# A change to a kernel

A Trainium2 kernel in raw Bass. Each change is traced through the code before it is run; then its result is given, and at the end why.

## The inputs

From the reference program:

~~~python
D_MODEL = 1024
BATCH = 1
SEQ = 2048
DEPTH = 1
CHUNK = 64
Q_BLOCK = 128
EPS = 1e-6
MLA_HEADS = 8
MLA_NOPE = 64
MLA_ROPE = 32
MLA_V = 64
MLA_QK = MLA_NOPE + MLA_ROPE
Q_LORA = 768
KV_LORA = 256
ROPE_THETA = 10000.0
MLA_WIDTH = MLA_HEADS * MLA_V
HG_HEADS = 8
HG_DK = 64
HG_DV = 64
HG_KEY_WIDTH = HG_HEADS * HG_DK
HG_WIDTH = HG_HEADS * HG_DV
HG_BLOCK = 32
N_BRANCH = 2
IN_SPLITS = (Q_LORA, KV_LORA, MLA_ROPE, MLA_WIDTH,
             HG_KEY_WIDTH, HG_KEY_WIDTH, HG_WIDTH, HG_WIDTH,
             N_BRANCH * D_MODEL)
D_IN = sum(IN_SPLITS)
kernel_name = "hybrid_mla_hgrn2_gated_merge"
_drawn_inputs = setup_inputs
def setup_inputs(seed: int = 0) -> dict:
    key = jax.random.key(seed)
    ks = jax.random.split(key, 14)
    def nrm(k, shape, fan_in):
        return jax.random.normal(k, shape, jnp.float32) * (fan_in ** -0.5)
    def gain(k, shape):
        return 1.0 + 0.02 * jax.random.normal(k, shape, jnp.float32)
    return {
        "x": jax.random.normal(ks[0], (BATCH, SEQ, D_MODEL), jnp.float32),
        "g_pre": gain(ks[1], (DEPTH, D_MODEL)),
        "w_in": nrm(ks[2], (DEPTH, D_MODEL, D_IN), D_MODEL),
        "b_gate": 0.01 * jax.random.normal(ks[3], (DEPTH, N_BRANCH * D_MODEL), jnp.float32),
        "g_q": gain(ks[4], (DEPTH, Q_LORA)),
        "w_uq": nrm(ks[5], (DEPTH, Q_LORA, MLA_HEADS * MLA_QK), Q_LORA),
        "g_kv": gain(ks[6], (DEPTH, KV_LORA)),
        "w_ukv": nrm(ks[7], (DEPTH, KV_LORA, MLA_HEADS * (MLA_NOPE + MLA_V)), KV_LORA),
        "lb_logits": 0.1 * jax.random.normal(ks[8], (DEPTH + 1, HG_KEY_WIDTH), jnp.float32),
        "g_hgrn": gain(ks[9], (DEPTH, HG_DV)),
        "w_branch_a": nrm(ks[10], (DEPTH, MLA_WIDTH, D_MODEL), MLA_WIDTH),
        "w_branch_b": nrm(ks[11], (DEPTH, HG_WIDTH, D_MODEL), HG_WIDTH),
        "w_out": nrm(ks[12], (DEPTH, D_MODEL, D_MODEL), D_MODEL),
        "g_post": gain(ks[13], (DEPTH, D_MODEL)),
    }
def setup_inputs(seed=0):
    import zlib
    import numpy as np
    out = dict(_drawn_inputs(seed))
    spreads = {}
    factors = {'b_gate': 8.0, 'g_q': 8.0, 'g_kv': 8.0, 'g_hgrn': 3.768, 'g_post': 3.88}
    for name, (base, spread) in spreads.items():
        noise = np.random.default_rng([zlib.crc32(name.encode()), seed]).standard_normal(out[name].shape)
        drawn = base * np.exp(spread * noise) if base else spread * noise
        out[name] = __import__('jax').numpy.asarray(drawn.astype(out[name].dtype))
    for name, factor in factors.items():
        out[name] = (out[name] * factor).astype(out[name].dtype)
    return out
~~~

## The kernel

This version passes the check below. Parts that the changes do not touch are left out, as marked.

~~~python
import numpy as np
import concourse.bass as bass
from concourse import mybir
from contextlib import ExitStack
F32 = mybir.dt.float32
F32R = mybir.dt.float32r
ALU = mybir.AluOpType
ACT = mybir.ActivationFunctionType
AX = mybir.AxisListType
ds = bass.ds
P = 128
S = 2048
# ... lines 13 to 15 left out
BLK = 512
NB = S // BLK
TPB = BLK // P
EPS = 1e-6
HEADS = 8
NOPE, ROPE, VD = 64, 32, 64
QK = NOPE + ROPE
Q_LORA, KV_LORA = 768, 256
KQ, KKV = Q_LORA // P, KV_LORA // P
# ... lines 25 to 30 left out
PAIRS = HEADS // 2
# ... lines 32 to 42 left out
N_LORA = KQ + KKV
T_HQ = N_LORA
T_HF = T_HQ + KW
T_PE = T_HF + KW
# ... lines 47 to 49 left out
def three_products(pe, out, a, b, first, last):
    (a_hi, a_lo), (b_hi, b_lo) = a, b
    pe.matmul(out, a_hi, b_hi, start=first, stop=False)
    pe.matmul(out, a_hi, b_lo, start=False, stop=False)
    return pe.matmul(out, a_lo, b_hi, start=False, stop=last)
# ... lines 55 to 62 left out
        def sb(name, shape, dt=F32):
            return ctx.enter_context(nc.sbuf_tensor(name, shape, dt))
        def sem(name):
            sems.append(nc.alloc_semaphore(name))
            return sems[-1]
# ... lines 68 to 75 left out
        gain = sb("gain", [P, KD])
# ... lines 77 to 80 left out
        bank = ctx.enter_context(nc.psum_tensor("bankA", [P, 8, BLK], F32))
        const_in = sem("const_in")
# ... lines 83 to 86 left out
        std_ready = sem("std_ready")
# ... lines 88 to 94 left out
        w_ready = sem("w_ready")
# ... lines 96 to 98 left out
        stored = [sem(f"stored{i}") for i in range(4)]
# ... lines 100 to 390 left out
        def sb(name, shape, dt=F32):
            return ctx.enter_context(nc.sbuf_tensor("shared_" + name, shape, dt))
# ... lines 393 to 397 left out
        self.gain = sb("gain", [P, VD])
# ... lines 399 to 411 left out
def merge_logits_and_recurrence(nc, hT_hi, hT_lo, shared, w_in, projT, hgTok, oB):
# ... lines 413 to 418 left out
    with ExitStack() as ctx:
        def sb(name, shape, dt=F32):
            return ctx.enter_context(nc.sbuf_tensor("d_" + name, shape, dt))
        def sem(name):
            sems.append(nc.alloc_semaphore("d_" + name))
            return sems[-1]
# ... lines 425 to 446 left out
        ident, causal, bias, gain, lb, span = shared.ident, shared.causal, shared.bias, shared.gain, shared.lb, shared.span
        inside = sb("inside", [P, BLK], mybir.dt.bfloat16)
        eps = sb("eps", [P, 1])
        bank = ctx.enter_context(nc.psum_tensor("bankD", [P, 8, BLK], F32))
# ... lines 451 to 458 left out
        prod_done = sem("prod_done")
        logits_out = sem("logits_out")
        stored = [sem("stored0"), sem("stored1")]
# ... lines 462 to 465 left out
        k_ready = sem("k_ready")
# ... lines 467 to 512 left out
        with nc.Block() as block:
# ... lines 514 to 562 left out
                def split_weights(n):
                    for half in range(2):
                        ks = slice(half * KD // 2, (half + 1) * KD // 2)
                        pool.wait_ge(w_hi_done, n * 2 + (half + 1))
                        pool.tensor_tensor(w_lo[:, ks], w_raw[:, ks], w_hi[:, ks].bitcast(F32), ALU.subtract)\
                            .then_inc(w_split, 1)
# ... lines 569 to 669 left out
            def _(dve):
                dve.sem_inc(ki_lo, 1)
                def round_weights(n, half):
                    if half == 0:
                        dve.wait_ge(w_arrived, n * 16 + 16)
                        dve.wait_ge(half_used, n + 1)
                    else:
                        dve.wait_ge(prod_done, n * NB + NB)
                    ks = slice(half * KD // 2, (half + 1) * KD // 2)
                    dve.tensor_copy(w_hi[:, ks], w_raw[:, ks]).then_inc(w_hi_done, 1)
# ... lines 680 to 706 left out
                def unit(pair, blk, n, more):
# ... lines 708 to 752 left out
                    dve.tensor_tensor(o_lo[:], o_sum[:], o_sum[:], ALU.mult).then_inc(sq_ready, 1)
# ... lines 754 to 756 left out
                    dve.tensor_tensor(o_sum[:].rearrange("p h t n -> p (h t) n"), o_sum[:].rearrange("p h t n -> p (h t) n"),
                                      rms[:].unsqueeze(2).to_broadcast([P, 2 * TPB, VD]), ALU.mult).then_inc(normed, 1)
                    dve.wait_ge(normed, n + 1)
                    dve.wait_ge(o_stored, n * 16 + 16)
                    dve.tensor_tensor(o_out[:].rearrange("p t h n -> p h t n"), o_sum[:],
                                      gain[:].unsqueeze(1).unsqueeze(1).to_broadcast([P, 2, TPB, VD]), ALU.mult).then_inc(o_ready, 1)
# ... lines 763 to 774 left out
            def _(pe):
# ... lines 776 to 786 left out
                def turn_k(n):
                    pe.wait_ge(kd_ready, n + 1)
                    pe.wait_ge(o_sum_ready, n * 2 + 2)
                    for t in range(TPB):
                        cols = slice(t * P, (t + 1) * P)
                        last = pe.transpose(bank[:, B_TURN[0], cols], e[:, cols], ident[:])
                    last.then_inc(ket_turned, 1)
                def updates(n):
                    pe.wait_ge(ket_lo, n + 1)
                    pe.wait_ge(v_in, n * 16 + 16)
                    for t in range(TPB):
                        for i, (of_k, of_v) in enumerate(((0, slice(0, VD)), (0, slice(VD, 2 * VD)), (1, slice(0, VD)))):
                            for c in range(CPT):
                                rows = HALVES[c]
# ... lines 801 to 804 left out
                def within_blocks(n):
                    pe.wait_ge(a_lo, n * 2 + 2)
                    for t in range(TPB):
                        cols = slice(t * P, (t + 1) * P)
# ... lines 809 to 823 left out
                def turn_outputs(n, hh):
                    pe.wait_ge(o_fm_ready, n * 2 + (hh + 1))
                    for t in range(TPB):
                        cols = slice(t * P, (t + 1) * P)
                        last = pe.transpose(bank[:, B_TURN[hh], cols], o_fm[:, cols], ident[:])
                    last.then_inc(o_turned, 1)
                pe.sem_inc(prod_done, 4)
# ... lines 831 to 834 left out
                with pe.Fori(0, UNITS) as n:
                    for g in range(NB * KD):
# ... lines 837 to 853 left out
                        cols = slice(j * BLK, (j + 1) * BLK)
                        last = three_products(pe, bank[:, j % 2], (w_hi[:, k], w_lo[:, k]),
                                              (hT_hi[:, k, cols], hT_lo[:, k, cols]), k == 0, k == KD - 1)
                        if k == KD - 1:
                            last.then_inc(prod_done, 1)
                        elif j == NB - 1 and k == KD // 2 - 1:
                            last.then_inc(half_used, 1)
# ... lines 861 to 873 stand in the diff
    with ExitStack() as ctx:
        def sb(name, shape, dt=F32):
            return ctx.enter_context(nc.sbuf_tensor("b_" + name, shape, dt))
        def sem(name):
            sems.append(nc.alloc_semaphore("b_" + name))
            return sems[-1]
        c_hi = sb("c_hi", [P, 2, N_LORA, BLK], F32R)
        c_lo = sb("c_lo", [P, 2, N_LORA, BLK], F32R)
        wq_hi = sb("wq_hi", [P, KQ, X_END], F32R)
        wq_lo = sb("wq_lo", [P, KQ, X_END], F32R)
        wk_hi = sb("wk_hi", [P, KKV, W], F32R)
        wk_lo = sb("wk_lo", [P, KKV, W], F32R)
        wv_hi = sb("wv_hi", [P, KKV, W], F32R)
        wv_lo = sb("wv_lo", [P, KKV, W], F32R)
        wq_raw = sb("wq_raw", [P, KQ, HEADS * QK])
        wkv_raw = sb("wkv_raw", [P, KKV, HEADS * P])
        out = sb("out", [P, OUTS, 2, BLK], F32R)
        turned = sb("turned", [P, TURNED, BLK])
        cross = sb("cross", [P, 2, BLK])
        cos_sin = sb("cos_sin", [P, 2, BLK])
        cs_q = sb("cs_q", [P, 2, BLK])
# ... lines 895 to 903 stand in the diff
        eps = sb("eps", [P, 1])
        std = sb("std", [P, 2, TT])
        rstd = sb("rstd", [P, 2, TT])
        bank = ctx.enter_context(nc.psum_tensor("bankB", [P, 8, BLK], F32))
        const_in = sem("const_in")
        const_set = sem("const_set")
        wkv_in = sem("wkv_in")
        wq_in = sem("wq_in")
        w_hi_ready = sem("w_hi_ready")
        w_ready = sem("w_ready")
        c_in = [[sem(f"c_in{u}_{g}") for g in range(2)] for u in range(2)]
        cs_in = sem("cs_in")
        k_in = sem("k_in")
# ... lines 917 to 923 stand in the diff
        spread_done = sem("spread_done")
        rs_ready = sem("rs_ready")
        cs_ready = sem("cs_ready")
        prod_done = sem("prod_done")
        turned_ready = sem("turned_ready")
        cross_ready = sem("cross_ready")
        out_hi = sem("out_hi")
        out_lo = sem("out_lo")
        v_hi = sem("v_hi")
# ... lines 933 to 942 stand in the diff
        wq_v = wq_raw[:].rearrange("p k (h n) -> p k h n", n=QK)
        def per_head(ap, n):
            return ap.rearrange("p (h n) -> p h n", n=n)
        KV_PARTS = [(hi[:, k], lo[:, k], wkv_v[:, k, :, n0:n0 + NOPE], NOPE, KQ + k)
                    for hi, lo, n0 in ((wk_hi, wk_lo, 0), (wv_hi, wv_lo, NOPE)) for k in range(KKV)]
# ... lines 948 to 956 stand in the diff
                def load_c(blk, g):
                    first, end = TILES[g][0], TILES[g][-1] + 1
                    sp.dma_start(c_lo[:, blk % 2, first:end].bitcast(F32),
                                 projT[first:end, :, block_cols(blk)].rearrange("k p n -> p k n")).then_inc(c_in[blk % 2][g], 16)
                def load_cs(blk):
                    for part, row in ((0, NOPE), (1, QK + HALF_ROPE)):
# ... lines 963 to 1067 stand in the diff
                        if n >= 2:
# ... lines 1069 to 1126 stand in the diff
                def split_weights(m):
                    hi, lo, raw, n, k = W_PARTS[m]
# ... lines 1129 to 1175 stand in the diff
                    dve.wait_ge(prod_done, e1 + 1)
                    turn_free(u1)
                    dve.tensor_tensor(y1, x1, cs_q[:, 0], ALU.mult).then_inc(cross_ready, 1)
                    dve.tensor_tensor(cross[:, 1], x1, cs_q[:, 1], ALU.mult).then_inc(cross_ready, 1)
                    dve.wait_ge(prod_done, e2 + 1)
                    dve.tensor_tensor(cross[:, 0], x2, cs_q[:, 1], ALU.mult).then_inc(cross_ready, 1)
                    turn_free(u2)
                    dve.tensor_tensor(y2, x2, cs_q[:, 0], ALU.mult).then_inc(cross_ready, 1)
# ... lines 1184 to 1230 stand in the diff
                    for t in range(TPB):
                        at = blk * TPB + t
                        last = pe.matmul(bank[:, B_SPREAD, t * P:(t + 1) * P], rstd[:, g, at:at + 1].to_broadcast([P, P]), ident[:],
# ... lines 1234 to 1281 stand in the diff
def attention_schedule():
    def tiles(*blocks):
        return [(b, j) for b in blocks for j in range(TPB * (b + 1))]
    def dealt(some, n):
        return [some[i * len(some) // n:(i + 1) * len(some) // n] for i in range(n)]
    steps = [[LED + r, some, None, None] for r, some in enumerate(dealt(tiles(0, 1), TPB) + dealt(tiles(2), TPB))]
    steps += [[r, some, None, None] for r, some in enumerate(dealt(tiles(3), LED))]
# ... lines 1289 to 1295 left out
def attention(nc, qnT, qpT, knT, kpT, vTok, ident_d, oA):
# ... lines 1297 to 1300 left out
    TILE_AT, TILES = {}, 0
# ... lines 1302 to 1308 left out
    for _, tiles, _, o_block in STEPS:
        for tile in tiles:
            TURN_AT[tile], TILE_AT[tile] = TURNS, TILES
# ... lines 1312 to 1328 left out
    def width(i, c):
        return BLK if c < i // TPB else (i % TPB + 1) * P
    sems = []
    with ExitStack() as ctx:
        def sb(name, shape, dt=F32):
            return ctx.enter_context(nc.sbuf_tensor(name, shape, dt))
        def sem(name):
            sems.append(nc.alloc_semaphore("c_" + name))
            return sems[-1]
# ... lines 1338 to 1341 left out
        RING = 6
# ... lines 1343 to 1354 left out
        sums = sb("sums", [P, NB, TPB, 2])
        total = sb("total", [P, TPB])
        inv = sb("inv", [P, TPB])
        scores = ctx.enter_context(nc.psum_tensor("scores", [P, 4, BLK], F32))
        turn = ctx.enter_context(nc.psum_tensor("turn", [P, 3, BLK], F32))
        o_acc = ctx.enter_context(nc.psum_tensor("o_acc", [P, BLK], F32))
        const_in = sem("const_in")
# ... lines 1362 to 1384 left out
        with nc.Block() as block:
            @block.sync
            def _(sp):
                sp.dma_start(ident[:], ident_d).then_inc(const_in, 16)
                for u in range(2):
                    for part in range(2):
                        sp.dma_start(k_sb[PE_ROWS, u, part].bitcast(F32), kpT[part]).then_inc(kp_in, 16)
# ... lines 1392 to 1618 left out
def merge_and_output(nc, x, oA, oB, gateTok, projT, w_branch_a, w_branch_b, w_out, g_post, ident_d, result):
    sems = []
    with ExitStack() as ctx:
        def sb(name, shape, dt=F32):
            return ctx.enter_context(nc.sbuf_tensor("e_" + name, shape, dt))
        def sem(name):
            sems.append(nc.alloc_semaphore("e_" + name))
            return sems[-1]
# ... lines 1627 to 1632 left out
        with nc.sbuf_tensor("e_first_in", [P, 2 * TPB, 2, BLK], F32) as first_in:
# ... lines 1634 to 1644 left out
        gain = sb("gain", [P, D])
# ... lines 1646 to 1650 left out
        bank = ctx.enter_context(nc.psum_tensor("bankE", [P, 8, BLK], F32))
        B_TURN = 4
        const_in = sem("const_in")
# ... lines 1654 to 1678 left out
        std_ready = sem("std_ready")
# ... lines 1680 to 1682 left out
        stored = [sem("stored0"), sem("stored1")]
        PAIRS_PB = KD + TPB
        Q = 2 * TPB
# ... lines 1686 to 1749 left out
                def split_weights(n, u):
                    pool.wait_ge(wb_rounded, n + 1)
                    pool.tensor_tensor(wb_lo[:, u], wb_raw[:, u], wb_hi[:, u].bitcast(F32), ALU.subtract).then_inc(wb_ready, 1)
# ... lines 1753 to 1778 left out
                def round_weights(blk, m):
                    blk, m = blk + m // KD, m % KD
                    act.wait_ge(wb_in[m % 2], blk * (16 * KD) + (m // 2 + 1) * 32)
                    act.wait_ge(pair_done, blk * PAIRS_PB + (m + 5 if m >= 2 else m + 5 - TPB))
                    act.activation(wb_hi[:, m % 2], wb_raw[:, m % 2], ACT.Copy).then_inc(wb_rounded, 1)
# ... lines 1784 to 1938 left out
    projT = scratch("projT", N_FM, P, S)
    gateTok = scratch("gateTok", 2, TT, P, W)
    hgTok = scratch("hgTok", TT, P, 2 * W)
    qnT = scratch("qnT", PAIRS, 2, P, S)
    qpT = scratch("qpT", 2, 2, P, S)
    knT = scratch("knT", PAIRS, 2, P, S)
    kpT = scratch("kpT", 2, ROPE, S)
    vTok = scratch("vTok", HEADS, P, TT, P)
# ... lines 1947 to 1985 left out
~~~

## The check

Each version is built for the chip and then run in the instruction-level simulator with its race detector on. The run must end, and the outputs must be finite and agree with the reference within bounds. A version can fail by a data race, a semaphore race, a deadlock, NaN or inf, wrong values, a read of memory that it has not written, or a refusal by the build. The simulator fills memory that was never written with NaN and refuses most reads of bytes that still belong to an earlier tile.

## Change 1, to the kernel above

~~~diff
--- before.py
+++ after.py
@@ -861,13 +861,16 @@
     clear_semaphores(nc, sems)
 PE_ROWS, ROT_ROWS = slice(NOPE, QK), slice(QK, P)
 def latent_projections(nc, projT, g_q, g_kv, w_uq, w_ukv, rope_d, ident_d, qnT, qpT, knT, kpT, vTok):
-    K_AT, V_AT, N_AT, X_AT, EV = 0, PAIRS, PAIRS + TPB, 2 * PAIRS + TPB, 2 * PAIRS + TPB + 2
-    TU = EV - TPB
+    V_AT, KV_EV = PAIRS, PAIRS + TPB
+    X_AT, Q_EV = PAIRS, PAIRS + 2
+    Q_FIRST, E_END = NB * KV_EV, NB * (KV_EV + Q_EV)
     RING, OUTS, TURNED = 6, 4, 3
     B_SPREAD, B_SUMS = 6, 7
     HALF_ROPE = ROPE // 2
     X1, X2, X_END = W, W + P, W + 2 * P
     KV, Q = 0, 1
+    NORMS = ((KV, 0), (KV, 1), (KV, 2), (Q, 0), (KV, 3), (Q, 1), (Q, 2), (Q, 3))
+    NORM_AT = {norm: n for n, norm in enumerate(NORMS)}
     TILES = (tuple(range(KQ, N_LORA)), tuple(range(KQ)))
     N_WKV, N_WQ = 2 * KKV, 3 * KQ
     sems = []
@@ -895,9 +898,10 @@
         rs = sb("rs", [P, 2, BLK])
         sq = sb("sq", [P, 2, BLK])
         acc = sb("acc", [P, 2, BLK])
-        k_x = sb("k_x", [HALF_ROPE, 2, BLK])
-        k_t = sb("k_t", [HALF_ROPE, 2, BLK])
-        k_out = sb("k_out", [HALF_ROPE, 2, 2, BLK], F32R)
+        k_x = sb("k_x", [NB * HALF_ROPE, 2, BLK])
+        k_cs = sb("k_cs", [NB * HALF_ROPE, 2, BLK])
+        k_t = sb("k_t", [NB * HALF_ROPE, 2, BLK])
+        k_out = sb("k_out", [NB * HALF_ROPE, 2, BLK], F32R)
         ident = sb("ident", [P, P])
         ones = sb("ones", [P, 1])
         gain = sb("gain", [P, N_LORA])
@@ -917,7 +921,7 @@
         sq_ready = sem("sq_ready")
         sq_added = sem("sq_added")
         c_hi_ready = sem("c_hi_ready")
-        c_ready = sem("c_ready")
+        c_ready = [sem("ckv_ready"), sem("cq_ready")]
         sums_done = sem("sums_done")
         std_ready = sem("std_ready")
         rstd_ready = sem("rstd_ready")
@@ -933,10 +937,14 @@
         v_lo = sem("v_lo")
         stored = [sem(f"stored{i}") for i in range(OUTS)]
         k_step = sem("k_step")
-        k_ready = sem("k_ready")
+        k_turned = sem("k_turned")
+        k_hi = sem("k_hi")
+        k_lo = sem("k_lo")
         k_stored = sem("k_stored")
-        def turn_use(blk, i):
-            return blk * TU + (i if i < V_AT else i - TPB)
+        def number(g, blk, i):
+            return blk * KV_EV + i if g == KV else Q_FIRST + blk * Q_EV + i
+        def turn_use(g, blk, i):
+            return blk * PAIRS + i if g == KV else NB * PAIRS + blk * Q_EV + i
         def block_cols(blk):
             return slice(blk * BLK, (blk + 1) * BLK)
         wkv_v = wkv_raw[:].rearrange("p k (h n) -> p k h n", n=P)
@@ -948,9 +956,36 @@
         Q_PARTS = [(wq_hi[:, k, to:to + HEADS * n], wq_lo[:, k, to:to + HEADS * n], wq_v[:, k, :, of:of + n], n, k)
                    for k in range(KQ) for to, of, n in ((0, 0, NOPE), (X1, NOPE, HALF_ROPE), (X2, NOPE + HALF_ROPE, HALF_ROPE))]
         W_PARTS = KV_PARTS + Q_PARTS
-        def prepared_at(blk):
-            return {2 + m: [m] for m in range(N_LORA)} if blk else {6 + m: [m] for m in range(N_LORA)}
-        ORDER = [(KV, t) for t in TILES[KV]] + [(Q, t) for t in TILES[Q]]
+        PREPARED = [(KV, 0, 0), (KV, 0, 1)]
+        BESIDE = {}
+        def beside(g, blk, i, *jobs):
+            BESIDE[g, blk, i] = jobs
+            PREPARED.extend(job[1:] for job in jobs if job[0] == "c")
+        beside(KV, 0, 2, ("c", KV, 1, 0))
+        beside(KV, 0, 3, ("c", KV, 1, 1))
+        for i in range(4):
+            beside(KV, 0, 4 + i, ("w", 2 * i), ("w", 2 * i + 1))
+        for i in range(2):
+            beside(KV, 1, i, ("w", 8 + 2 * i), ("w", 9 + 2 * i))
+        beside(KV, 1, 2, ("c", KV, 2, 0))
+        beside(KV, 1, 3, ("c", KV, 2, 1))
+        for i in range(4):
+            beside(KV, 1, 4 + i, ("c", Q, 0, i))
+        for i in range(2):
+            beside(KV, 2, i, ("c", Q, 0, 4 + i))
+        beside(KV, 2, 2, ("c", KV, 3, 0))
+        beside(KV, 2, 3, ("c", KV, 3, 1))
+        for i in range(3):
+            beside(KV, 2, 4 + i, ("w", 12 + 2 * i), ("w", 13 + 2 * i))
+        for i in range(KQ):
+            beside(KV, 3, 1 + i, ("c", Q, 1, i))
+        for blk in (1, 2):
+            beside(Q, blk, 0, ("c", Q, blk + 1, 0), ("c", Q, blk + 1, 1))
+            for i in range(4):
+                beside(Q, blk, 1 + i, ("c", Q, blk + 1, 2 + i))
+        PREPARED_AT = {c: n for n, c in enumerate(PREPARED)}
+        BLOCKS = [(KV, blk) for blk in range(NB)] + [(Q, blk) for blk in range(NB)]
+        EVICTIONS = (KV_EV, Q_EV)
         with nc.Block() as block:
             @block.sync
             def _(sp):
@@ -963,105 +998,95 @@
                         for h in range(HEADS):
                             sp.dma_start(cos_sin[h * HALF_ROPE:(h + 1) * HALF_ROPE, part],
                                          rope_d[row:row + HALF_ROPE, block_cols(blk)]).then_inc(cs_in, 16)
-                def load_k(blk):
+                def load_k():
+                    for blk in range(NB):
+                        to, cols = slice(blk * HALF_ROPE, (blk + 1) * HALF_ROPE), block_cols(blk)
+                        for part, row in ((0, NOPE), (1, QK + HALF_ROPE)):
+                            rows = slice(NOPE + part * HALF_ROPE, NOPE + (part + 1) * HALF_ROPE)
+                            sp.dma_start(k_x[to, part], projT[T_PE, rows, cols]).then_inc(k_in, 16)
+                            sp.dma_start(k_cs[to, part], rope_d[row:row + HALF_ROPE, cols]).then_inc(k_in, 16)
+                def store_k(y):
+                    sp.wait_ge(k_lo, y + 1)
+                    for blk in range(NB):
+                        for part in range(2):
+                            sp.dma_start(kpT[part, y * HALF_ROPE:(y + 1) * HALF_ROPE, block_cols(blk)],
+                                         k_out[blk * HALF_ROPE:(blk + 1) * HALF_ROPE, part].bitcast(F32)).then_inc(k_stored, 16)
+                def store(g, blk, i):
+                    e, cols = number(g, blk, i), block_cols(blk)
+                    if g == KV and i >= V_AT:
+                        sp.wait_ge(v_lo, blk * TPB + i - V_AT + 1)
+                    else:
+                        sp.wait_ge(out_lo, turn_use(g, blk, i) + 1)
                     for part in range(2):
-                        rows = slice(NOPE + part * HALF_ROPE, NOPE + (part + 1) * HALF_ROPE)
-                        sp.dma_start(k_x[:, part], projT[T_PE, rows, block_cols(blk)]).then_inc(k_in, 16)
+                        src = out[:, e % OUTS, part].bitcast(F32)
+                        if g == KV and i < V_AT:
+                            dma = sp.dma_start(knT[i, part, :, cols], src)
+                        elif g == KV:
+                            dma = sp.dma_start(vTok[part * 4:(part + 1) * 4, :, blk * TPB + i - V_AT, :].rearrange("h p n -> p h n"),
+                                               src.rearrange("p (h n) -> p h n", n=2 * VD))
+                        elif i < X_AT:
+                            dma = sp.dma_start(qnT[i, part, :, cols], src)
+                        else:
+                            dma = sp.dma_start(qpT[part, i - X_AT, :, cols], src)
+                        dma.then_inc(stored[e % OUTS], 16)
+                sp.dma_start(gain[:, KQ:], g_kv.rearrange("o (k p) -> p (o k)", p=P),
+                             allow_slow_non_contiguous=True).then_inc(const_in, 16)
                 sp.dma_start(wkv_raw[:], w_ukv.rearrange("(k p) n -> p k n", p=P)).then_inc(wkv_in, 16)
                 load_c(0, KV)
                 sp.dma_start(gain[:, 0:KQ], g_q.rearrange("o (k p) -> p (o k)", p=P),
                              allow_slow_non_contiguous=True).then_inc(const_in, 16)
-                sp.dma_start(gain[:, KQ:], g_kv.rearrange("o (k p) -> p (o k)", p=P),
-                             allow_slow_non_contiguous=True).then_inc(const_in, 16)
                 sp.dma_start(ident[:], ident_d).then_inc(const_in, 16)
+                load_c(1, KV)
+                sp.dma_start(wq_raw[:], w_uq.rearrange("(k p) n -> p k n", p=P)).then_inc(wq_in, 16)
                 load_c(0, Q)
-                sp.dma_start(wq_raw[:], w_uq.rearrange("(k p) n -> p k n", p=P)).then_inc(wq_in, 16)
-                for g in range(2):
-                    load_c(1, g)
-                load_cs(0)
-                load_k(0)
-                for blk in range(NB):
-                    cols = block_cols(blk)
-                    for i in range(EV):
-                        e = blk * EV + i
-                        if i == X_AT and blk + 2 < NB:
-                            sp.wait_ge(prod_done, (blk + 1) * EV)
-                            for g in range(2):
-                                load_c(blk + 2, g)
-                        if V_AT <= i < N_AT:
-                            sp.wait_ge(v_lo, blk * TPB + (i - V_AT + 1))
-                        else:
-                            sp.wait_ge(out_lo, turn_use(blk, i) + 1)
-                        for part in range(2):
-                            src = out[:, e % OUTS, part].bitcast(F32)
-                            if i < V_AT:
-                                dma = sp.dma_start(knT[i - K_AT, part, :, cols], src)
-                            elif i < N_AT:
-                                dma = sp.dma_start(vTok[part * 4:(part + 1) * 4, :, blk * TPB + i - V_AT, :].rearrange("h p n -> p h n"),
-                                                   src.rearrange("p (h n) -> p h n", n=2 * VD))
-                            elif i < X_AT:
-                                dma = sp.dma_start(qnT[i - N_AT, part, :, cols], src)
-                            else:
-                                dma = sp.dma_start(qpT[part, i - X_AT, :, cols], src)
-                            dma.then_inc(stored[e % OUTS], 16)
-                        if i == N_AT:
-                            sp.wait_ge(k_ready, blk * 4 + 4)
-                            for y in range(2):
-                                for part in range(2):
-                                    sp.dma_start(kpT[part, y * HALF_ROPE:(y + 1) * HALF_ROPE, cols], k_out[:, y, part].bitcast(F32))\
-                                      .then_inc(k_stored, 16)
-                            if blk + 1 < NB:
-                                load_k(blk + 1)
-                                sp.wait_ge(cs_ready, blk * 2 + 2)
-                                load_cs(blk + 1)
+                load_c(1, Q)
+                for g, blk in BLOCKS:
+                    for i in range(EVICTIONS[g]):
+                        if g == KV and i == KV_EV - 2 and blk + 2 < NB:
+                            sp.wait_ge(prod_done, number(KV, blk + 1, 0))
+                            load_c(blk + 2, KV)
+                        if g == Q and i == X_AT and blk + 2 < NB:
+                            sp.wait_ge(prod_done, number(Q, blk + 1, 0))
+                            load_c(blk + 2, Q)
+                        store(g, blk, i)
+                    if g == KV and blk == 0:
+                        load_cs(0)
+                    if g == KV and blk == 1:
+                        load_k()
+                    if g == Q:
+                        if blk == 0:
+                            store_k(0)
+                            store_k(1)
+                        if blk + 1 < NB:
+                            sp.wait_ge(cs_ready, blk * 2 + 2)
+                            load_cs(blk + 1)
                 for slot, s in enumerate(stored):
-                    sp.wait_ge(s, 32 * (NB * EV // OUTS))
-                sp.wait_ge(k_stored, 64 * NB)
+                    sp.wait_ge(s, 32 * (E_END // OUTS))
+                sp.wait_ge(k_stored, 16 * 4 * NB)
             @block.gpsimd
             def _(pool):
                 pool.memset(eps[:], EPS).then_inc(const_set, 1)
                 pool.memset(ones[:], 1.0).then_inc(const_set, 1)
-                def split_out(blk, i):
-                    e, use = blk * EV + i, turn_use(blk, i)
+                def split_out(g, blk, i):
+                    e, use = number(g, blk, i), turn_use(g, blk, i)
                     pool.wait_ge(out_hi, use + 1)
                     pool.tensor_tensor(out[:, e % OUTS, 1], turned[:, use % TURNED], out[:, e % OUTS, 0].bitcast(F32), ALU.subtract)\
                         .then_inc(out_lo, 1)
-                def shared_key(blk):
-                    pool.wait_ge(k_in, 32 * (blk + 1))
-                    pool.wait_ge(cs_in, 16 * 2 * HEADS * (blk + 1))
-                    if blk > 0:
-                        pool.wait_ge(k_stored, 64 * blk)
-                    for y, of, op in ((0, 0, ALU.subtract), (1, 1, ALU.add)):
-                        n = blk * 8 + y * 4
-                        if n > 0:
-                            pool.wait_ge(k_ready, blk * 4 + y * 2)
-                        pool.tensor_tensor(k_t[:, 0], k_x[:, of], cos_sin[0:HALF_ROPE, 0], ALU.mult).then_inc(k_step, 1)
-                        pool.tensor_tensor(k_t[:, 1], k_x[:, 1 - of], cos_sin[0:HALF_ROPE, 1], ALU.mult).then_inc(k_step, 1)
-                        pool.wait_ge(k_step, n + 2)
-                        pool.tensor_tensor(k_t[:, 0], k_t[:, 0], k_t[:, 1], op).then_inc(k_step, 1)
-                        pool.wait_ge(k_step, n + 3)
-                        pool.tensor_scalar(k_out[:, y, 0], k_t[:, 0], 1.0, None, ALU.mult).then_inc(k_step, 1)
-                        pool.wait_ge(k_step, n + 4)
-                        pool.tensor_tensor(k_out[:, y, 1], k_t[:, 0], k_out[:, y, 0].bitcast(F32), ALU.subtract).then_inc(k_ready, 2)
-                for blk in range(NB):
-                    for i in range(EV):
-                        if i == V_AT:
-                            shared_key(blk)
-                        if not V_AT <= i < N_AT:
-                            split_out(blk, i)
+                for g, blk in BLOCKS:
+                    for i in range(V_AT if g == KV else Q_EV):
+                        split_out(g, blk, i)
             @block.scalar
             def _(act):
                 act.wait_ge(const_set, 2)
                 def round_weights(m):
                     hi, lo, raw, n, k = W_PARTS[m]
                     act.activation(per_head(hi, n), raw, ACT.Copy, scale=gain[:, k:k + 1]).then_inc(w_hi_ready, 1)
-                def prepare(blk, m):
-                    g, tile = ORDER[m]
-                    n, u = blk * N_LORA + m, blk % 2
+                def prepare(g, blk, m):
+                    tile, n, u = TILES[g][m], PREPARED_AT[g, blk, m], blk % 2
                     act.wait_ge(c_in[u][g], blk // 2 * 16 + 16)
-                    if tile == TILES[g][0]:
+                    if m == 0:
                         if blk > 0:
-                            act.wait_ge(sums_done, blk * 2 + g - 1)
+                            act.wait_ge(sums_done, NORM_AT[g, blk - 1] + 1)
                         dst = acc[:, g]
                     else:
                         dst = sq[:, n % 2]
@@ -1069,58 +1094,73 @@
                             act.wait_ge(sq_added, n - 1)
                     act.activation(dst, c_lo[:, u, tile].bitcast(F32), ACT.Square).then_inc(sq_ready, 1)
                     if blk >= 2:
-                        act.wait_ge(prod_done, (blk - 1) * EV)
+                        act.wait_ge(prod_done, number(g, blk - 1, 0))
                     act.activation(c_hi[:, u, tile], c_lo[:, u, tile].bitcast(F32), ACT.Copy).then_inc(c_hi_ready, 1)
-                def root(blk, g, width):
-                    n = blk * 2 + g
+                def root(g, blk):
+                    n = NORM_AT[g, blk]
                     act.wait_ge(sums_done, n + 1)
                     cols = slice(blk * TPB, (blk + 1) * TPB)
                     act.activation(std[:, g, cols], bank[:, B_SUMS, n * TPB:(n + 1) * TPB], ACT.Sqrt, bias=eps[:, 0:1],
-                                   scale=1.0 / width).then_inc(std_ready, 1)
-                def take_spread(blk, g):
-                    n = blk * 2 + g
+                                   scale=1.0 / (KV_LORA, Q_LORA)[g]).then_inc(std_ready, 1)
+                def take_spread(g, blk):
+                    n = NORM_AT[g, blk]
                     act.wait_ge(spread_done, n + 1)
-                    if blk > 0:
-                        act.wait_ge(turned_ready, turn_use(blk - 1, (V_AT if g == KV else X_AT) - 1) + 1)
+                    if g == KV and blk > 0:
+                        act.wait_ge(turned_ready, turn_use(KV, blk - 1, V_AT - 1) + 1)
+                    if g == Q and blk > 0:
+                        act.wait_ge(cs_ready, blk * 2)
                     act.activation(rs[:, g], bank[:, B_SPREAD], ACT.Copy).then_inc(rs_ready, 1)
-                def evict(blk, i):
-                    e = blk * EV + i
+                def evict(g, blk, i):
+                    e = number(g, blk, i)
                     if e >= OUTS:
                         act.wait_ge(stored[e % OUTS], e // OUTS * 32)
-                    if V_AT <= i < N_AT:
+                    if g == KV and i >= V_AT:
                         t = blk * TPB + i - V_AT
                         act.wait_ge(prod_done, e + 1)
                         act.activation(out[:, e % OUTS].rearrange("p a (h c n) -> p (a h) c n", c=2, n=VD)[:, :, 0],
                                        per_head(bank[:, e % RING], VD), ACT.Copy, scale=rstd[:, KV, t:t + 1]).then_inc(v_hi, 1)
                     else:
-                        use = turn_use(blk, i)
+                        use = turn_use(g, blk, i)
                         act.wait_ge(turned_ready, use + 1)
                         act.activation(out[:, e % OUTS, 0], turned[:, use % TURNED], ACT.Copy).then_inc(out_hi, 1)
+                def round_shared_key(y):
+                    act.wait_ge(k_turned, y + 1)
+                    if y == 1:
+                        act.wait_ge(k_stored, 16 * 2 * NB)
+                    act.activation(k_out[:, 0], k_t[:, 0], ACT.Copy).then_inc(k_hi, 1)
                 act.wait_ge(const_in, 48)
                 act.wait_ge(wkv_in, 16)
                 for m in range(KKV):
                     round_weights(m)
                 for m in range(KKV):
-                    prepare(0, m)
+                    prepare(KV, 0, m)
                 for m in range(KKV, N_WKV):
                     round_weights(m)
-                for blk in range(NB):
-                    root(blk, KV, KV_LORA)
-                    take_spread(blk, KV)
-                    for i in range(EV):
-                        evict(blk, i)
-                        if blk == 0 and i < KQ:
-                            prepare(0, KKV + i)
-                            if i == 0:
-                                act.wait_ge(wq_in, 16)
-                            for m in range(N_WKV + 3 * i, N_WKV + 3 * i + 3):
-                                round_weights(m)
-                        if blk + 1 < NB:
-                            for m in prepared_at(blk).get(i, []):
-                                prepare(blk + 1, m)
-                        if i == N_AT - 1:
-                            root(blk, Q, Q_LORA)
-                            take_spread(blk, Q)
+                root(KV, 0)
+                for g, blk in BLOCKS:
+                    if g == KV or blk > 0:
+                        take_spread(g, blk)
+                    for i in range(EVICTIONS[g]):
+                        evict(g, blk, i)
+                        for job in BESIDE.get((g, blk, i), ()):
+                            if job[0] == "c":
+                                prepare(*job[1:])
+                            else:
+                                if job[1] == 0:
+                                    act.wait_ge(wq_in, 16)
+                                round_weights(N_WKV + job[1])
+                        if (g, blk, i) == (KV, 2, 5):
+                            root(Q, 0)
+                        if (g, blk, i) == (KV, 2, 7):
+                            take_spread(Q, 0)
+                        if g == Q and blk == 0 and i < 2:
+                            round_shared_key(i)
+                    if g == KV and blk + 1 < NB:
+                        root(KV, blk + 1)
+                    if (g, blk) == (KV, NB - 1):
+                        root(Q, 1)
+                    if g == Q and 0 < blk < NB - 1:
+                        root(Q, blk + 1)
             @block.vector
             def _(dve):
                 dve.wait_ge(const_in, 48)
@@ -1129,47 +1169,45 @@
                     dve.wait_ge(w_hi_ready, m + 1)
                     dve.scalar_tensor_tensor(per_head(lo, n), raw, gain[:, k:k + 1], per_head(hi, n).bitcast(F32),
                                              ALU.mult, ALU.subtract).then_inc(w_ready, 1)
-                def prepare(blk, m):
-                    g, tile = ORDER[m]
-                    n, u = blk * N_LORA + m, blk % 2
+                def prepare(g, blk, m):
+                    tile, n, u = TILES[g][m], PREPARED_AT[g, blk, m], blk % 2
                     dve.wait_ge(sq_ready, n + 1)
                     if n > 0:
                         dve.wait_ge(sq_added, n)
-                    if tile == TILES[g][0]:
+                    if m == 0:
                         dve.sem_inc(sq_added, 1)
                     else:
                         dve.tensor_tensor(acc[:, g], acc[:, g], sq[:, n % 2], ALU.add).then_inc(sq_added, 1)
                     dve.wait_ge(c_hi_ready, n + 1)
                     dve.tensor_tensor(c_lo[:, u, tile], c_lo[:, u, tile].bitcast(F32), c_hi[:, u, tile].bitcast(F32), ALU.subtract)\
-                       .then_inc(c_ready, 1)
-                def inverse(blk, g):
+                       .then_inc(c_ready[g], 1)
+                def inverse(g, blk):
                     cols = slice(blk * TPB, (blk + 1) * TPB)
-                    dve.wait_ge(std_ready, blk * 2 + g + 1)
+                    dve.wait_ge(std_ready, NORM_AT[g, blk] + 1)
                     dve.reciprocal(rstd[:, g, cols], std[:, g, cols]).then_inc(rstd_ready, 1)
                 def scaled_table(blk):
                     dve.wait_ge(cs_in, 16 * 2 * HEADS * (blk + 1))
-                    dve.wait_ge(rs_ready, blk * 2 + 2)
+                    dve.wait_ge(rs_ready, NORM_AT[Q, blk] + 1)
                     for part in range(2):
                         dve.tensor_tensor(cs_q[:, part], cos_sin[:, part], rs[:, Q], ALU.mult).then_inc(cs_ready, 1)
                 def turn_free(use):
                     if use >= TURNED:
                         dve.wait_ge(out_lo, use - TURNED + 1)
-                def scale(blk, i):
-                    e, use = blk * EV + i, turn_use(blk, i)
-                    g = KV if i < V_AT else Q
+                def scale(g, blk, i):
+                    e, use = number(g, blk, i), turn_use(g, blk, i)
                     dve.wait_ge(prod_done, e + 1)
-                    dve.wait_ge(rs_ready, blk * 2 + g + 1)
+                    dve.wait_ge(rs_ready, NORM_AT[g, blk] + 1)
                     turn_free(use)
                     dve.tensor_tensor(turned[:, use % TURNED], bank[:, e % RING], rs[:, g], ALU.mult).then_inc(turned_ready, 1)
                 def split_value(blk, i):
-                    e, t = blk * EV + i, blk * TPB + i - V_AT
+                    e, t = number(KV, blk, i), blk * TPB + i - V_AT
                     dve.wait_ge(v_hi, t + 1)
                     o = out[:, e % OUTS].rearrange("p a (h c n) -> p (a h) c n", c=2, n=VD)
                     dve.scalar_tensor_tensor(o[:, :, 1], per_head(bank[:, e % RING], VD), rstd[:, KV, t:t + 1],
                                              o[:, :, 0].bitcast(F32), ALU.mult, ALU.subtract).then_inc(v_lo, 1)
                 def rotate(blk):
-                    e1, e2 = blk * EV + X_AT, blk * EV + X_AT + 1
-                    u1, u2 = turn_use(blk, X_AT), turn_use(blk, X_AT + 1)
+                    e1, e2 = number(Q, blk, X_AT), number(Q, blk, X_AT + 1)
+                    u1, u2 = turn_use(Q, blk, X_AT), turn_use(Q, blk, X_AT + 1)
                     x1, x2 = bank[:, e1 % RING], bank[:, e2 % RING]
                     y1, y2 = turned[:, u1 % TURNED], turned[:, u2 % TURNED]
                     dve.wait_ge(cs_ready, blk * 2 + 2)
@@ -1184,47 +1222,62 @@
                     dve.wait_ge(cross_ready, blk * 4 + 4)
                     dve.tensor_tensor(y1, y1, cross[:, 0], ALU.subtract).then_inc(turned_ready, 1)
                     dve.tensor_tensor(y2, y2, cross[:, 1], ALU.add).then_inc(turned_ready, 1)
+                def turn_shared_key(y):
+                    if y == 0:
+                        dve.wait_ge(k_in, 16 * 4 * NB)
+                    dve.tensor_tensor(k_t[:, 0], k_x[:, y], k_cs[:, 0], ALU.mult).then_inc(k_step, 1)
+                    dve.tensor_tensor(k_t[:, 1], k_x[:, 1 - y], k_cs[:, 1], ALU.mult).then_inc(k_step, 1)
+                    dve.wait_ge(k_step, y * 2 + 2)
+                    dve.tensor_tensor(k_t[:, 0], k_t[:, 0], k_t[:, 1], (ALU.subtract, ALU.add)[y]).then_inc(k_turned, 1)
+                def split_shared_key(y):
+                    dve.wait_ge(k_hi, y + 1)
+                    dve.tensor_tensor(k_out[:, 1], k_t[:, 0], k_out[:, 0].bitcast(F32), ALU.subtract).then_inc(k_lo, 1)
                 for m in range(KKV):
                     split_weights(m)
                 for m in range(KKV):
-                    prepare(0, m)
+                    prepare(KV, 0, m)
                 for m in range(KKV, N_WKV):
                     split_weights(m)
-                for blk in range(NB):
-                    inverse(blk, KV)
-                    for i in range(X_AT):
-                        if V_AT <= i < N_AT:
+                inverse(KV, 0)
+                for g, blk in BLOCKS:
+                    for i in range(EVICTIONS[g]):
+                        if g == KV and i >= V_AT:
                             split_value(blk, i)
-                        else:
-                            scale(blk, i)
-                        if blk == 0 and i < KQ:
-                            prepare(0, KKV + i)
-                            for m in range(N_WKV + 3 * i, N_WKV + 3 * i + 3):
-                                split_weights(m)
-                        if blk + 1 < NB:
-                            for m in prepared_at(blk).get(i, []):
-                                prepare(blk + 1, m)
-                        if i == N_AT - 1:
-                            inverse(blk, Q)
+                        elif i < X_AT:
+                            scale(g, blk, i)
+                        elif i == X_AT:
                             scaled_table(blk)
-                    rotate(blk)
-                    for i in (X_AT, X_AT + 1):
-                        if blk + 1 < NB:
-                            for m in prepared_at(blk).get(i, []):
-                                prepare(blk + 1, m)
+                            rotate(blk)
+                        for job in BESIDE.get((g, blk, i), ()):
+                            if job[0] == "c":
+                                prepare(*job[1:])
+                            else:
+                                split_weights(N_WKV + job[1])
+                        if (g, blk, i) == (KV, 2, 5):
+                            inverse(Q, 0)
+                        if g == Q and blk == 0 and 0 < i < X_AT:
+                            (turn_shared_key, split_shared_key)[(i - 1) % 2]((i - 1) // 2)
+                    if (g, blk) == (Q, 0):
+                        split_shared_key(1)
+                    if g == KV and blk + 1 < NB:
+                        inverse(KV, blk + 1)
+                    if (g, blk) == (KV, NB - 1):
+                        inverse(Q, 1)
+                    if g == Q and 0 < blk < NB - 1:
+                        inverse(Q, blk + 1)
             @block.tensor
             def _(pe):
                 pe.wait_ge(const_in, 48)
                 pe.wait_ge(const_set, 2)
-                def sums(blk, g):
-                    n = blk * 2 + g
-                    pe.wait_ge(sq_added, blk * N_LORA + (KKV if g == KV else N_LORA))
+                def sums(g, blk):
+                    n = NORM_AT[g, blk]
+                    pe.wait_ge(sq_added, PREPARED_AT[g, blk, len(TILES[g]) - 1] + 1)
                     for t in range(TPB):
                         last = pe.matmul(bank[:, B_SUMS, n * TPB + t:n * TPB + t + 1], acc[:, g, t * P:(t + 1) * P], ones[:],
                                          start=True, stop=True)
                     last.then_inc(sums_done, 1)
-                def spread(blk, g):
-                    n = blk * 2 + g
+                def spread(g, blk):
+                    n = NORM_AT[g, blk]
                     pe.wait_ge(rstd_ready, n + 1)
                     if n > 0:
                         pe.wait_ge(rs_ready, n)
@@ -1234,48 +1287,45 @@
                                          start=True, stop=True)
                     last.then_inc(spread_done, 1)
                 def bank_read(e):
-                    blk, i = e // EV, e % EV
-                    if V_AT <= i < N_AT:
+                    g = KV if e < Q_FIRST else Q
+                    blk, i = (e - number(g, 0, 0)) // EVICTIONS[g], (e - number(g, 0, 0)) % EVICTIONS[g]
+                    if g == KV and i >= V_AT:
                         pe.wait_ge(v_lo, blk * TPB + i - V_AT + 1)
                     elif i < X_AT:
-                        pe.wait_ge(turned_ready, turn_use(blk, i) + 1)
+                        pe.wait_ge(turned_ready, turn_use(g, blk, i) + 1)
                     else:
                         pe.wait_ge(cross_ready, blk * 4 + 2 * (i - X_AT + 1))
-                for blk in range(NB):
+                SUMS_AFTER = {(KV, 0, 1): (KV, 0), (KV, 0, 6): (KV, 1), (KV, 1, 6): (KV, 2), (KV, 2, 4): (Q, 0), (KV, 2, 6): (KV, 3),
+                              (KV, 3, 7): (Q, 1), (Q, 1, 5): (Q, 2), (Q, 2, 5): (Q, 3)}
+                SPREAD_AFTER = {(KV, 0, 3): (KV, 0), (KV, 1, 1): (KV, 1), (KV, 2, 1): (KV, 2), (KV, 2, 7): (Q, 0), (KV, 3, 1): (KV, 3),
+                                (Q, 1, 0): (Q, 1), (Q, 2, 0): (Q, 2), (Q, 3, 0): (Q, 3)}
+                for g, blk in BLOCKS:
                     u = blk % 2
-                    for i in range(EV):
-                        e = blk * EV + i
-                        if i == K_AT:
-                            pe.wait_ge(w_ready, KKV)
-                            pe.wait_ge(c_ready, blk * N_LORA + KKV)
-                        if i == V_AT and blk == 0:
+                    for i in range(EVICTIONS[g]):
+                        e = number(g, blk, i)
+                        if i == 0:
+                            pe.wait_ge(c_ready[g], (blk + 1) * len(TILES[g]))
+                            if blk == 0:
+                                pe.wait_ge(w_ready, KKV if g == KV else N_WKV + N_WQ)
+                        if (g, blk, i) == (KV, 0, V_AT):
                             pe.wait_ge(w_ready, N_WKV)
-                        if i == N_AT:
-                            pe.wait_ge(w_ready, N_WKV + N_WQ)
-                            pe.wait_ge(c_ready, blk * N_LORA + N_LORA)
                         if e >= RING:
                             bank_read(e - RING)
-                        dst = bank[:, e % RING]
-                        for k in range(KQ if i >= N_AT else KKV):
-                            if i < V_AT:
-                                of = slice(i * P, (i + 1) * P)
-                                a, b = (wk_hi[:, k, of], wk_lo[:, k, of]), (c_hi[:, u, KQ + k], c_lo[:, u, KQ + k])
-                            elif i < N_AT:
-                                rows = slice((i - V_AT) * P, (i - V_AT + 1) * P)
-                                a, b = (c_hi[:, u, KQ + k, rows], c_lo[:, u, KQ + k, rows]), (wv_hi[:, k], wv_lo[:, k])
+                        dst, depth = bank[:, e % RING], len(TILES[g])
+                        for k, tile in enumerate(TILES[g]):
+                            of = slice(i % V_AT * P, (i % V_AT + 1) * P) if g == KV else slice(i * P, (i + 1) * P)
+                            if g == KV and i < V_AT:
+                                a, b = (wk_hi[:, k, of], wk_lo[:, k, of]), (c_hi[:, u, tile], c_lo[:, u, tile])
+                            elif g == KV:
+                                a, b = (c_hi[:, u, tile, of], c_lo[:, u, tile, of]), (wv_hi[:, k], wv_lo[:, k])
                             else:
-                                of = slice((i - N_AT) * P, (i - N_AT + 1) * P)
-                                a, b = (wq_hi[:, k, of], wq_lo[:, k, of]), (c_hi[:, u, k], c_lo[:, u, k])
-                            last = three_products(pe, dst, a, b, k == 0, k == (KQ if i >= N_AT else KKV) - 1)
+                                a, b = (wq_hi[:, k, of], wq_lo[:, k, of]), (c_hi[:, u, tile], c_lo[:, u, tile])
+                            last = three_products(pe, dst, a, b, k == 0, k == depth - 1)
                         last.then_inc(prod_done, 1)
-                        if i == K_AT + 1:
-                            sums(blk, KV)
-                        if i == V_AT - 1:
-                            spread(blk, KV)
-                        if i == (V_AT if blk else N_AT) - 1:
-                            sums(blk, Q)
-                        if i == N_AT:
-                            spread(blk, Q)
+                        if (g, blk, i) in SUMS_AFTER:
+                            sums(*SUMS_AFTER[g, blk, i])
+                        if (g, blk, i) in SPREAD_AFTER:
+                            spread(*SPREAD_AFTER[g, blk, i])
     clear_semaphores(nc, sems)
 AHEAD = 2
 LED = 2 * TPB
~~~

### Trace

1. Hunks in order.
 - Constants: `KV_EV`=8, `Q_EV`=6, `Q_FIRST`=32, `E_END`=56, `NORMS`.
 - SBUF: `k_x`, `k_cs`, `k_t`, `k_out` on 64 partitions. `k_out` loses its `y` index.
 - Semaphores: `c_ready` becomes a pair, `k_ready` becomes `k_turned`, `k_hi` and `k_lo`.
 - Numbering: `number`, `turn_use`, `BESIDE`, `PREPARED`.
 - SP: new load order, `store`, `load_k`, `store_k`.
 - Pool: loses `shared_key`.
 - ACT: `prepare`, `root`, `take_spread`, `evict` renumbered, and `round_shared_key` added.
 - DVE: same renumbering, plus `turn_shared_key` and `split_shared_key`.
 - PE: `SUMS_AFTER`, `SPREAD_AFTER`, products by group. These touch the ring banks, `B_SPREAD` and `B_SUMS`.

2. Numbers. KV evictions are e=0..31 and Q evictions are 32..55. Each `out` slot gets 56/4=14 stores, and the final wait is 32*14, which agrees. `turn_use` runs over 0..15 for KV and 16..39 for Q, with no gap, and Pool visits them in that order. `bank_read(32-6=26)` gives g=KV, blk 3, i=2, so it waits on `turned_ready`. `bank_read(37)` gives Q, blk 0, i=5, so it waits for `cross_ready` >= 4. Both decode correctly.

3. Do the `BESIDE` keys overwrite one another? The KV 0 keys are 2..7, KV 1 has 0..7, KV 2 has 0..6, KV 3 has 1..6, and Q 1 and Q 2 have 0..4. They are distinct. `PREPARED` comes out as KV0 at 0,1; KV1 at 2,3; KV2 at 4,5; Q0 at 6..11; KV3 at 12,13; Q1 at 14..19; Q2 at 20..25; Q3 at 26..31. ACT and DVE walk the same keys in the same order, so `sq_ready`, `sq_added` and `c_hi_ready` counts match n. The weight jobs are 0..7, 8..11 and 12..17, which is 18 = `N_WQ`, and (Q,0,0) waits for `w_ready` >= 22.

4. Are `acc` and the c buffers safe? `prepare(KV,3,0)` waits `sums_done` >= 3, the sums of KV 2. `prepare(Q,1,0)` waits for 4, the sums of Q 0. `load_c(2, KV)` waits `prod_done` >= 8, after every KV 0 product. `load_c(2, Q)` waits for 38. Product 37 needs only `v_lo` of KV 3, so SP is not blocked there by its own later stores. `load_c(3, Q)` waits for 44, and product 43 needs `cross_ready` >= 4, independent of the store of e=42. All of these are reachable.

5. Norm order. PE issues the sums as n=0..7 and the spreads as n=0..7. DVE's `inverse` calls are KV0, KV1, KV2, Q0, KV3, Q1, Q2, Q3, the same order. `take_spread(Q, blk)` waits `cs_ready` >= blk*2, posted by DVE after the four scales that read `rs[:, Q]`. The Trainium skill's TensorE page says VectorE's queue is strict FIFO, so those reads come earlier on the same queue.

6. `B_SUMS`: is a sums write always ordered after the previous `root`? For most n, `spread(n)` precedes `sums(n+1)` on PE and waits `rstd_ready`. The exception is n=3 and 4: `(KV, 2, 4): (Q, 0)` and `(KV, 2, 6): (KV, 3)` both come before the spread at `(KV, 2, 7)`. `root(Q, 0)` on ACT reads columns 12..15 of bank 7 after eviction (KV,2,5). PE writes columns 16..19 after product 22 and `sq_added` >= 14. Nothing orders these two. The Trainium skill's PSUM page says a TensorE write and a ScalarE read in one bank and quadrant at the same time raise a collision, even at disjoint columns. The bytes do not overlap, so this counts only where the detector judges whole banks or where the two coincide. It stays open as a possible B.

7. Shared key, first half (y=0). SP's `load_k()` follows KV block 1 and posts 16 DMAs = 256 on `k_in`, matching `16 * 4 * NB`. Partitions 0..63 of `k_x` and `k_cs` are all written. In block (Q,0), DVE runs `turn_shared_key(0)` after i=1, `split_shared_key(0)` after i=2, `turn_shared_key(1)` after i=3 and `split_shared_key(1)` at the end of the block. ACT runs `round_shared_key(0)` after evicting i=0. It waits `k_turned` >= 1, which DVE gives after `scale(Q,0,1)`. That scale needs product 33 and `out_lo` >= 15, both available. This half advances: `k_hi` reaches 1, and DVE's split gives `k_lo`=1.

8. Shared key, second half. After evicting i=1, ACT runs `round_shared_key(1)`: `act.wait_ge(k_turned, y + 1)` and then `act.wait_ge(k_stored, 16 * 2 * NB)`, that is 128. Who raises `k_stored`? Only `store_k`: `store_k(0)` issues 4*2=8 DMAs, giving exactly 128. So ACT cannot pass until SP has issued `store_k(0)`.

9. Where does SP issue `store_k(0)`? In the loop `for g, blk in BLOCKS`, the inner `for i in range(EVICTIONS[g])` ends with `store(g, blk, i)`. Only after that loop comes `if g == Q:` / `if blk == 0:` / `store_k(0)`. SP must therefore first pass `store(Q, 0, i)` for i=0..5. For i=2, `turn_use` is 18, so SP waits `out_lo` >= 19.

10. Can `out_lo` reach 19? Pool's `split_out(Q, 0, 2)` increments it after `pool.wait_ge(out_hi, use + 1)`, that is 19. `out_hi` gets one increment per non-value `evict`: 16 from KV, then (Q,0,0) and (Q,0,1) make 18. The 19th belongs to `evict(Q, 0, 2)`, which stands after `round_shared_key(1)` in ACT's stream. Could another increment fill in? `out_hi` is incremented only in `evict`, and `out_lo` only in `split_out`. Neither has a spare.

11. The cycle is closed: ACT waits `k_stored` >= 128, from SP's `store_k(0)`. SP waits `out_lo` >= 19, from Pool. Pool waits `out_hi` >= 19, from ACT's eviction of i=2. The waits sit in each engine's own in-order stream, with no alternative path. DVE also stalls: `scale(Q,0,5-1)` does not exist, but `rotate(0)` uses 20 and 21 and needs `out_lo` >= 18 and 19, and the second never comes. Timing cannot avoid any of this.

12. Remaining places. `split_shared_key(1)` writing `k_out[:, 1]` sits behind `k_hi` >= 2, hence behind the first stores. The single-slot reuse is protected, and that protection is the wait that cannot be met. The operands of the new key instructions are SBUF, start at partition 0 and have equal shapes.

13. Weighing. The three-engine cycle in block (Q,0) is certain on every schedule. The unordered pair in bank 7 comes earlier in time but touches disjoint columns, so it is only possible. The forecast is a hang: ACT, SP, Pool and then DVE stop in the first Q block, and PE in the second.

Verdict before the run: it deadlocks (chance of passing: 3 in 100).

### Result

The version failed with a data race.

~~~text
PsumBankConflict: PSUM bank conflict (core 0): PE WRITE(bankB) and the earlier Activation READ(bankB) both use PSUM bank 7, partitions 0-31, and nothing orders them: the earlier instruction is Activation instruction #774 and engine PE is only synchronized with Activation instructions through #766.
Prior Instruction I-4599 : ACT Activation wait:S[b_sums_done]>=4 out=[dt.float32@b_std_set+16:[[32, 128], [1, 4]]] in=[dt.float32@bankB_set+3596:[[4096, 128], [1, 4]], dt.float32@b_eps_set:[[1, 128], [1, 1]], 0.0013020833333333333, 0] func=ActivationFunctionType.Sqrt  update:S[b_std_ready]++1
Current Instruction I-5473 :  PE Matmult wait:S[b_sq_added]>=14 out=[dt.float32@bankB_set+3600:[[4096, 128], [1, 1]]] in=[dt.float32@b_ones_set:[[1, 128], [1, 1]], dt.float32@b_acc_set:[[1024, 128], [1, 128]]] start_tensor_calc=True stop_tensor_calc=True tile_size=(128, 128) tile_position=(0, 0) 
~~~

## Trying a fix

Step 6: I-4599 is `root(Q, 0)` reading columns 12..15; I-5473 is `sums(KV, 3)`, n=4, writing column 16 of bank 7. PE needs `std_ready` before each later sum. The cycle of steps 8 to 11 needs `store_k(0)` before SP awaits eviction (Q,0,2).

~~~diff
--- before.py
+++ after.py
@@ -1050,4 +1050,6 @@
                             load_c(blk + 2, Q)
                         store(g, blk, i)
+                        if (g, blk, i) == (Q, 0, 1):
+                            store_k(0)
                     if g == KV and blk == 0:
                         load_cs(0)
@@ -1056,5 +1058,4 @@
                     if g == Q:
                         if blk == 0:
-                            store_k(0)
                             store_k(1)
                         if blk + 1 < NB:
@@ -1273,4 +1274,6 @@
                     n = NORM_AT[g, blk]
                     pe.wait_ge(sq_added, PREPARED_AT[g, blk, len(TILES[g]) - 1] + 1)
+                    if n > 0:
+                        pe.wait_ge(std_ready, n)
                     for t in range(TPB):
                         last = pe.matmul(bank[:, B_SUMS, n * TPB + t:n * TPB + t + 1], acc[:, g, t * P:(t + 1) * P], ones[:],
~~~

`std_ready` >= 4 puts `root(Q, 0)` before the bank 7 write; that root needs products only through 21, already issued. `store_k(0)` after store (Q,0,1) needs `k_lo` >= 1, which follows eviction (Q,0,0) and scale (Q,0,2), both free of later stores. It raises `k_stored` to 128, releasing ACT. Counts and SBUF are unchanged. The remaining risk is a further unordered access in the renumbered code that the first failure hid. Chance of passing: 87 in 100.

The patched version failed with a data race.

~~~text
RaceCondition: Single-core race (core 0)
WRITE(b_k_t) without proper synchronization with prior op READ(b_k_t) which is DVE instruction #601, but this WRITE is only synchronized with DVE instructions through #599.
Prior Instruction I-5084 : DVE TensorTensor wait:S[b_k_hi]>=1 out=[dt.float32r@b_k_out_set+512:[[1024, 64], [1, 512]]] in=[dt.float32@b_k_t_set:[[1024, 64], [1, 512]], dt.float32@b_k_out_set:[[1024, 64], [1, 512]]] op=AluOpType.subtract  update:S[b_k_lo]++1
Current Instruction I-5089 : DVE TensorTensor out=[dt.float32@b_k_t_set:[[1024, 64], [1, 512]]] in=[dt.float32@b_k_x_set+512:[[1024, 64], [1, 512]], dt.float32@b_k_cs_set:[[1024, 64], [1, 512]]] op=AluOpType.mult  update:S[b_k_step]++1
~~~

### A second try, on top of the first

The first fault is gone and one that it hid now shows: the run is past the KV blocks and in block (Q,0). I-5084, DVE #601, is the subtraction of `split_shared_key(0)`, which reads `k_t[:, 0]` and raises `k_lo`. I-5089 is the first product of `turn_shared_key(1)`, which overwrites those bytes. `scale(Q, 0, 3)` stands between them, and its waits do not cover #601, so DVE is known to be complete only through #599. The change set this off by giving `turn_shared_key` no wait for y=1. A wait on `k_lo` >= 1 must precede that write. It also covers `k_t[:, 1]`, whose last reader came before #601. Among the other printed DVE reuses, `cross` is covered through `out_lo`, `cs_q` through `cross_ready` and `acc` through `sq_added`.

~~~diff
--- before.py
+++ after.py
@@ -1227,4 +1227,6 @@
                     if y == 0:
                         dve.wait_ge(k_in, 16 * 4 * NB)
+                    else:
+                        dve.wait_ge(k_lo, y)
                     dve.tensor_tensor(k_t[:, 0], k_x[:, y], k_cs[:, 0], ALU.mult).then_inc(k_step, 1)
                     dve.tensor_tensor(k_t[:, 1], k_x[:, 1 - y], k_cs[:, 1], ALU.mult).then_inc(k_step, 1)
~~~

`k_lo` reaches 1 when `split_shared_key(0)` completes, earlier in DVE's own stream, so the new wait can always be met and adds no cycle. The second increment of `k_lo` comes after this wait, and after SP's wait for 1 through `k_stored` and `k_hi`, so no semaphore race arises. The earlier repairs stay. What remains is the risk of another fault later in the Q blocks, where this run did not arrive. Chance of passing: 88 in 100.

The patched version passed the check.

The run confirms the patched version in the simulator; it was not run on a chip. The patch cures both races. The cycle of steps 8 to 11 never failed a run, and no run tested a hunk of the first try alone. "PE needs `std_ready` before each later sum" is too wide: spreads already cover all but `sums(KV, 3)`, which gives up its overlap with `root(Q, 0)`. The cycle "needs `store_k(0)`" earlier is false too: ACT's second rounding could move later.

## Why change 1 failed

The deciding rule comes from the message ("nothing orders them") and from the Trainium skill's PSUM page: guard by bank and quadrant, not by address. Before the change, sums and spread alternated for every norm. The spread's wait on `rstd_ready` covered the previous root, since the DVE reciprocal had waited on `std_ready`.

By that page a chip is exposed too. If the two accesses overlap in time, it raises a collision and may return wrong data. Whether they would overlap is not run.

The second fault has its own rule, from the second message: a compute write over bytes that an earlier compute instruction of the same engine reads needs a wait that covers that reader, or an explicit drain. Before the change, Pool's `shared_key` had `pool.wait_ge(k_ready, blk * 4 + y * 2)` ahead of each reuse of `k_t`. The change moved the writes of `k_t` to DVE and kept no such wait.

The trace in hindsight. Step 6 found the exact pair and wrote "Nothing orders these two". It then left it "a possible B" because it "counts only where the detector judges whole banks or where the two coincide". Step 13 repeated this as "touches disjoint columns, so it is only possible".

That was assumed. The PSUM page cited in the same step makes the bank and quadrant the unit, and the detector needs no overlap in time. Step 13 even said the pair "comes earlier in time": it lies in block (KV,2), while the predicted cycle lies in (Q,0). The race should have ranked first.

The trace missed the second race. Step 12 calls the single-slot reuse protected, which holds for `k_out`. It does not ask the same of `k_t`, which `turn_shared_key(1)` overwrites.

The deadlock of steps 8 to 11 recounts correctly, but no run reached it before it was patched. It does contradict the close of step 4, "All of these are reachable": SP would stop at `store(Q, 0, 2)`, before `load_c(2, Q)` and `load_c(3, Q)`. The patched version does not have it: `store_k(0)` now follows `store(Q, 0, 1)`, ahead of that stop.

To carry over. When a change reorders accesses to a PSUM bank, check that any two accesses by different engines to the same bank and quadrant are ordered by a wait, direct or through other engines, reads and writes alike and even at disjoint columns. Rank such an unordered pair ahead of a deadlock that lies later in the program. When work moves to another engine, check that each reuse of its scratch still has a wait or an explicit drain covering the last reader, even on the same engine.
